# A change to a kernel

A Trainium2 kernel in raw Bass. Each change is traced through the code before it is run; then its result is given, and at the end why.

## The inputs

From the reference program:

~~~python
D_MODEL = 1024
BATCH = 1
SEQ = 1024
DEPTH = 1
DEC_BATCH = 8
DEC_SEQ = 8
PAST_LEN = 8192
PAGE_SIZE = 128
H_A = 4
DK_A = 128
DV_A = 128
CONV_A = 4
CHUNK_A = 64
H_B = 4
DH_B = 128
H_IDX = 8
D_IDX = 64
TOPK_MAX = 256
Q_BLOCK = 128
N_BUCKETS = 32
MAX_DIST = 2048
D_FF = 2816
CONV_F = 3
EPS = 1e-6
QKV_A = H_A * (2 * DK_A + DV_A)
IN_SIZES = (QKV_A, H_A, H_A, H_A * DV_A, 3 * H_B * DH_B, H_IDX * D_IDX, D_IDX, H_IDX, D_MODEL, D_MODEL)
IN_TOTAL = sum(IN_SIZES)
kernel_name = 'hybrid_deltanet_dsa_convffn_step'
_drawn_inputs = setup_inputs
def setup_inputs(seed: int = 0) -> dict:
    key = jax.random.key(seed)
    ks = jax.random.split(key, 32)
    f32 = jnp.float32
    n_pages = PAST_LEN // PAGE_SIZE
    n_used = DEC_BATCH * n_pages
    n_pool = n_used + n_used // 4
    def nrm(k, shape, scale):
        return jax.random.normal(k, shape, f32) * scale
    page_table = jax.random.permutation(ks[0], n_pool)[:n_used].reshape(DEC_BATCH, n_pages).astype(jnp.int32)
    dt = jnp.exp(jax.random.uniform(ks[13], (DEPTH, H_A), f32, math.log(1e-3), math.log(1e-1)))
    return {
        'x_prompt': nrm(ks[1], (BATCH, SEQ, D_MODEL), 1.0),
        'x_sample': nrm(ks[2], (DEC_BATCH, DEC_SEQ, D_MODEL), 1.0),
        'cache_k': nrm(ks[3], (DEPTH, n_pool, PAGE_SIZE, H_B, DH_B), 1.0),
        'cache_v': nrm(ks[4], (DEPTH, n_pool, PAGE_SIZE, H_B, DH_B), 1.0),
        'cache_idx_k': nrm(ks[5], (DEPTH, n_pool, PAGE_SIZE, D_IDX), 1.0),
        'state_a_conv': nrm(ks[6], (DEPTH, DEC_BATCH, CONV_A - 1, QKV_A), 1.0),
        'state_a_rec': nrm(ks[7], (DEPTH, DEC_BATCH, H_A, DK_A, DV_A), 0.1),
        'state_ffn_conv': nrm(ks[8], (DEPTH, DEC_BATCH, CONV_F - 1, 2 * D_FF), 1.0),
        'page_table': page_table,
        'w_in': nrm(ks[9], (DEPTH, D_MODEL, IN_TOTAL), D_MODEL ** -0.5),
        'conv_a_w': nrm(ks[10], (DEPTH, CONV_A, QKV_A), CONV_A ** -0.5),
        'a_log': jnp.log(jax.random.uniform(ks[11], (DEPTH, H_A), f32, 1.0, 16.0)),
        'dt_bias': dt + jnp.log(-jnp.expm1(-dt)),
        'norm_a_g': 1.0 + nrm(ks[12], (DEPTH, DV_A), 0.02),
        'w_proj_a': nrm(ks[14], (DEPTH, H_A * DV_A, D_MODEL), (H_A * DV_A) ** -0.5),
        'w_proj_b': nrm(ks[15], (DEPTH, H_B * DH_B, D_MODEL), (H_B * DH_B) ** -0.5),
        'w_out': nrm(ks[16], (DEPTH, D_MODEL, D_MODEL), D_MODEL ** -0.5),
        'rel_bias': nrm(ks[17], (N_BUCKETS, H_B), 0.5),
        'norm1_g': 1.0 + nrm(ks[18], (DEPTH, D_MODEL), 0.02),
        'norm2_g': 1.0 + nrm(ks[19], (DEPTH, D_MODEL), 0.02),
        'w_up': nrm(ks[20], (DEPTH, D_MODEL, 2 * D_FF), D_MODEL ** -0.5),
        'conv_f_w': nrm(ks[21], (DEPTH, CONV_F, 2 * D_FF), CONV_F ** -0.5),
        'conv_f_b': nrm(ks[22], (DEPTH, 2 * D_FF), 0.02),
        'w_down': nrm(ks[23], (DEPTH, D_FF, D_MODEL), D_FF ** -0.5),
        'final_g': 1.0 + nrm(ks[24], (D_MODEL,), 0.02),
    }
def setup_inputs(seed=0):
    import zlib
    import numpy as np
    out = dict(_drawn_inputs(seed))
    spreads = {}
    factors = {'norm_a_g': 8.0, 'norm2_g': 2.807, 'conv_f_b': 4.082, 'final_g': 8.119, 'rel_bias': 3.41}
    for name, (base, spread) in spreads.items():
        noise = np.random.default_rng([zlib.crc32(name.encode()), seed]).standard_normal(out[name].shape)
        drawn = base * np.exp(spread * noise) if base else spread * noise
        out[name] = __import__('jax').numpy.asarray(drawn.astype(out[name].dtype))
    for name, factor in factors.items():
        out[name] = (out[name] * factor).astype(out[name].dtype)
    return out
~~~

## The kernel

This version passes the check below. Parts that the changes do not touch are left out, as marked.

~~~python
from contextlib import ExitStack
import numpy as np
import concourse.bass as bass
from concourse import mybir
F32 = mybir.dt.float32
F32R = mybir.dt.float32r
BF16 = mybir.dt.bfloat16
I32 = mybir.dt.int32
U32 = mybir.dt.uint32
ALU = mybir.AluOpType
ACT = mybir.ActivationFunctionType
AX = mybir.AxisListType
# ... lines 13 to 39 left out
PR_Z, PR_Q, PR_K, PR_GA, PR_GB, PR_N = 12, 16, 20, 24, 32, 40
# ... lines 41 to 103 left out
def program(nc, a, o, s):
    with ExitStack() as ctx:
# ... lines 106 to 110 left out
        def sem(name):
            phase.append(nc.alloc_semaphore(name))
            return phase[-1]
# ... lines 114 to 118 left out
        def sems(name, n):
            return [sem(f"{name}{k}") for k in range(n)]
        base = sb("base", BASE)
# ... lines 122 to 170 left out
        STG = [at(stg + b * T, T) for b in range(4)]
# ... lines 172 to 224 left out
        SUMSQ, RN1, PARTS = STG[2], STG[3], STG[1]
        assert top[0] <= ARENA, top[0]
        own_a, own_v, own_g, s_const = lasting("own_act"), lasting("own_dve"), lasting("own_pool"), lasting("consts_in")
        s_wix, s_x, s_wsm, s_wixg = sems("idx_weights_in", 4), sems("x_in", 4), sem("small_weights_in"), sem("idx_weights_scaled")
        s_sq, s_sqa1, s_sqmm, s_ln1 = sem("squares"), sem("squares_added"), sem("squares_summed"), sem("squares_log")
        s_std, s_xn, s_sel = sem("deviation"), sem("normed"), sem("selector")
        s_full, s_free = sems("pp_full", 2), sems("pp_free", 2)
# ... lines 232 to 234 left out
        s_pt, s_pix, s_pg = sem("page_table_in"), sem("page_rows"), sems("pages_in", 4)
        s_ktp, s_kte, s_dot, s_dotp = sem("kt_psum"), sems("kt_out", 2), sems("dots_done", 2), sems("dots_psum", 2)
        s_rle, s_cmb, s_sce = sems("relu_out", 2), sems("combined", 2), sem("scores_out")
        s_nk, s_nke = sem("new_scores_psum"), sem("new_scores_out")
        s_load, _, s_sto = sems("weights_in", 2), None, sems("stored", 4)
        s_vps, s_vst, s_vo = sem("v_psum"), sems("v_staged", 2), sems("v_stored", 2)
        s_qks, s_qkp, s_qke, s_qso = sem("qk_sample_in"), sem("qk_sample_psum"), sem("qk_sample_out"), sem("qk_sample_stored")
        s_ptr, s_lists, s_ltp, s_idx = sem("page_rows_in"), sem("lists"), sem("lists_psum"), sem("indices")
        s_lg, s_rpe, s_rpu = sem("prompt_dots"), sems("prompt_relu", 2), sems("prompt_relu_used", 2)
        s_seek, s_cnt, s_low, s_flip = sem("candidates"), sem("candidates_counted"), sem("candidate_too_high"), sem("bits_to_flip")
        s_thr, s_side = sem("thresholds"), sem("sides")
        s_kgi, s_kgm, s_kgu = sems("keys_in", 2), sems("keys_times_queries", 2), sems("keys_summed", 2)
        N_SEEK = BITS + 1
        s_qbc = sems("queries_in", 2)
        s_ci, s_cv, s_cva, s_cvo = sems("conv_in", 3), sem("conv_done"), sem("conv_silu"), sems("conv_stored", 4)
# ... lines 250 to 294 left out
        def thirds_out(act, out, b, func):
            act.activation(out[:, 0:2 * THIRD].rearrange("p (g n) -> p g n", n=THIRD),
                           PP[b][:, 0:1024].rearrange("p (g n) -> p g n", n=512)[:, :, 0:THIRD], func)
            return act.activation(out[:, 2 * THIRD:T], PP[b][:, 1024:1024 + T - 2 * THIRD], func)
# ... lines 299 to 301 left out
        with nc.Block() as block:
            @block.sync
            def _(sp):
# ... lines 305 to 313 left out
                sp.wait_ge(s_free[1], 3)
# ... lines 315 to 317 left out
                with sp.Fori(0, N_A // 2) as i:
                    for b in range(2):
                        for c in range(4):
                            sp.wait_ge(s_free[c % 2], i * 4 + (U0[c % 2] + 2 * b + c // 2 + 1))
                            sp.dma_start(s["PR"][bass.ds(i * 8 + (4 * b + c), 1), :, :].rearrange("o p n -> p (o n)"),
                                         STG[c]).then_inc(s_sto[c], 16)
# ... lines 324 to 328 left out
                sp.dma_start(QKS, s["PR"][PR_Q:PR_Q + 8, :, SEQ:T].rearrange("c p t -> p c t")).then_inc(s_qks, 16)
# ... lines 330 to 341 left out
                for g in range(16):
                    c = g % 4
                    sp.wait_ge(s_gat, g + 1)
                    sp.dma_start(s["PR"][PR_GA + g], STG[c]).then_inc(s_sto[c], 16)
# ... lines 346 to 390 left out
            def _(pe):
                pe.wait_ge(s_const, 32)
                uses = [0, 0]
                def project(b, K, weights, rhs, used=None):
                    n = uses[b] if used is None else used
                    if used is not None or n:
                        pe.wait_ge(s_free[b], n)
# ... lines 398 to 426 left out
                pe.wait_ge(s_free[0], uses[0])
# ... lines 428 to 433 left out
                pe.wait_ge(s_free[0], uses[0])
# ... lines 435 to 467 left out
                pe.wait_ge(s_free[1], uses[1])
# ... lines 469 to 535 left out
                for b in range(2):
                    pe.wait_ge(s_free[b], uses[b])
# ... lines 538 to 541 left out
                    for hh in range(2):
                        last = pe.transpose(BK[7][:, (2 * n + hh) * NS:(2 * n + hh + 1) * NS],
                                            LST[name][0:NS, hh * P:(hh + 1) * P], ident[0:NS, 0:NS])
                last.then_inc(s_ltp, 1)
                def norm_sums(n):
                    pe.wait_ge(s_sqa, n + 1)
                    if n:
                        pe.wait_ge(s_nrt, n)
                    for half in range(2):
                        last = pe.matmul(BK[6 + half], C("ONES"), SQ[n % 4][:, half * 512:(half + 1) * 512], start=True, stop=True)
                    last.then_inc(s_nmp, 1)
                pe.wait_ge(s_idx, 1)
                for g in range(GATES_FIRST, 16):
                    gate_chunk(g)
                    if 0 <= g - ROOT_AFTER < NORMED:
                        norm_sums(g - ROOT_AFTER)
            @block.scalar
            def _(act):
                own = Own(act, own_a)
                act.dma_start(const, a["CONST"]).then_inc(s_const, 16)
                act.dma_start(vec, a["VEC"]).then_inc(s_const, 16)
                for k in range(KD):
                    act.wait_ge(s_x[k // 2], 16)
                    if k >= 2:
                        act.wait_ge(s_sqa1, max(1, k - 2))
                    act.activation(STG[k % 2], X[:, k, :], ACT.Square).then_inc(s_sq, 1)
                act.wait_ge(s_sqmm, 1)
                act.wait_ge(s_const, 32)
                act.activation(STG[0][:, 0:SEQ], psum[:, 3072:4096], ACT.Ln, scale=1.0 / DM, bias=eps).then_inc(s_ln1, 1)
                act.wait_ge(s_sqmm, 2)
                act.activation(STG[0][:, SEQ:T], BK[6][:, 0:NS], ACT.Ln, scale=1.0 / DM, bias=eps).then_inc(s_ln1, 1)
                act.wait_ge(s_ln1, 2)
                act.activation(RN1, STG[0], ACT.Exp, scale=-0.5).then_inc(s_std, 1)
                act.wait_ge(s_full[0], 3)
                thirds_out(act, PARTS, 0, ACT.Copy).then_inc(s_free[0], 1)
                act.wait_ge(s_sm, 1)
                act.activation(smw[:, 0:NT, :], BK[6][:, 0:NT * 16].rearrange("p (t c) -> p t c", c=16), ACT.Copy)
                act.activation(smw[0:NS, NT, :], BK[6][0:NS, NT * 16:(NT + 1) * 16], ACT.Copy)
                act.activation(smw[:, NT + 1, :], BK[6][:, (NT + 1) * 16:(NT + 2) * 16], ACT.Copy).then_inc(s_smc, 1)
                with act.Fori(0, 8) as j:
                    for g in range(4):
                        for bb in range(2):
                            act.wait_ge(s_cmb[bb], j * 4 + g)
                            act.wait_ge(s_dotp[bb], j * 4 + (g + 1))
                            act.activation(RL[bb], BK[2 + bb], ACT.Relu).then_inc(s_rle[bb], 1)
                u = 0
                for i in TILES:
                    L = P * (i + 1)
                    for h in range(HI):
                        if u >= 2:
                            act.wait_ge(s_rpu[u % 2], u // 2)
                        act.wait_ge(s_lg, u + 1)
                        act.activation(RP[u % 2][:, 0:L], psum[:, 1024 * (u % 4):1024 * (u % 4) + L], ACT.Relu,
                                       scale=wabs[:, i, h:h + 1]).then_inc(s_rpe[u % 2], 1)
                        u += 1
                def chunk_out(n):
                    b = n % 2
# ... lines 599 to 605 stand in the diff
                        act.wait_ge(s_vo[t % 2], 16 * (t // 2))
                    act.wait_ge(s_vps, t + 1)
                    act.activation(VST[t % 2][0:n, :], BK[6 + t % 2][0:n, :], ACT.Copy).then_inc(s_vst[t % 2], 1)
                def sample_qk_out(b):
                    act.wait_ge(s_vo[b], 16 * (5 - b))
                    act.wait_ge(s_qkp, b + 1)
                    act.activation(VST[b][0:NS, :], BK[6 + b][0:NS, :], ACT.Copy).then_inc(s_qke, 1)
                def projection_out(n):
                    if n < 4 * N_A:
                        chunk_out(n)
                    elif n < 4 * N_A + NT + 1:
                        values_out(n - 4 * N_A)
                    else:
                        sample_qk_out(n - 4 * N_A - NT - 1)
                def gate_out(g):
                    act.wait_ge(s_sto[g % 4], 16 * (N_A + g // 4))
                    act.wait_ge(s_gp, g + 1)
                    thirds_out(act, STG[g % 4], g % 2, ACT.Sigmoid).then_inc(s_gat, 1)
                def count(step):
                    act.wait_ge(s_seek, step + 1)
                    for i in TILES:
                        last = act.activation(SEEN[i], SCP[i], ACT.Sign, scale=SIGN[:, i:i + 1],
                                              bias=CAND[:, i:i + 1], accum_out=CNT[:, i:i + 1])
                    last.then_inc(s_cnt, 1)
                n = 0
                for step in range(N_SEEK):
                    count(step)
                    for n in range(out_by(step), out_by(step + 1)):
                        projection_out(n)
                for n in range(out_by(N_SEEK), N_OUT):
                    projection_out(n)
                act.wait_ge(s_thr, 1)
                for i in TILES:
                    act.activation(SCP[i], SCP[i], ACT.Sign, scale=-1.0, bias=CAND[:, i:i + 1],
                                   accum_out=CNT[:, i:i + 1]).then_inc(s_side, 1)
                def silu(n):
                    act.wait_ge(s_cv, n + 2)
                    act.activation(CV[n % 4], CV[n % 4], ACT.Silu).then_inc(s_cva, 1)
                    if n < NORMED:
                        if n >= 4:
                            act.wait_ge(s_qkn, n - 3)
                        if n == 3:
                            act.wait_ge(s_qso, 32)
                        act.wait_ge(s_cva, n + 1)
                        act.activation(SQ[n % 4], CV[n % 4], ACT.Square).then_inc(s_sqa, 1)
                def root(n):
                    act.wait_ge(s_nmp, n + 1)
                    act.activation(SQ[n % 4], psum[:, 3072:4096], ACT.Ln, bias=eps).then_inc(s_nrt, 1)
                    act.wait_ge(s_nrt, n + 1)
                    act.activation(SQ[n % 4], SQ[n % 4], ACT.Exp, scale=-0.5).then_inc(s_nme, 1)
                for g in range(GATES_FIRST):
                    gate_out(g)
                silu(0)
                silu(1)
                for g in range(GATES_FIRST, 16):
                    gate_out(g)
                    if 0 <= g - ROOT_AFTER < NORMED:
# ... lines 663 to 667 left out
            def _(dve):
# ... lines 669 to 678 left out
                for k in range(KD):
                    dve.wait_ge(s_wix[k // 2], 16)
                    dve.tensor_scalar(WIX[:, k, :], WIX[:, k, :], V("g1", k), None, ALU.mult).then_inc(s_wixg, 1)
                    if k:
# ... lines 683 to 685 left out
                        dve.tensor_tensor(SUMSQ, STG[0] if k == 1 else SUMSQ, STG[k % 2], ALU.add).then_inc(s_sqa1, 1)
                dve.tensor_reduce(SEL, ident.rearrange("p (g r) -> p r g", g=4)[:, 0:16, :], AX.X, ALU.add).then_inc(s_sel, 1)
                dve.wait_ge(s_std, 1)
                def index_out(c):
# ... lines 690 to 696 left out
                    dve.tensor_tensor(out[:, 2 * THIRD:T], PP[b][:, 1024:1024 + T - 2 * THIRD], RN1[:, 2 * THIRD:T], ALU.mult).then_inc(s_free[b], 1)
# ... lines 698 to 709 left out
                dve.wait_ge(s_free[0], 2)
                dve.wait_ge(s_free[1], 3)
# ... lines 712 to 1019 left out
        BUFS = ["KC", "VC", "R", "D", "GM", "ATT", "BM", "BL0", "BL1", "TI", "UI", "YS", "KBG", "KDC", "VB", "NW", "QD", "VN"]
        TILE = [{n: take(HD) for n in BUFS} for _ in range(2)]
        TILE.append(TILE[0])
        SMALL = [{n: at(take(8), 8) for n in ("GB", "GC", "EX", "GD", "BG")} for _ in range(2)]
        SMALL.append(SMALL[0])
        ST = [at(take(HD), HD) for _ in range(2)]
        OSQ, OZ, ORT, ORN = [[at(TILE[0]["KC"] + (2 * n + b) * T, T) for b in range(2)] for n in range(4)]
        assert 8 * T <= len(BUFS) * HD
        EQ = at(TILE[1]["KC"], N_BUCKETS * P).rearrange("p (m n) -> p m n", m=N_BUCKETS)
        EQR = at(TILE[1]["KC"] + N_BUCKETS * P, N_BUCKETS * P).rearrange("p (m n) -> p m n", m=N_BUCKETS)
        assert 2 * N_BUCKETS * P <= len(BUFS) * HD
        GBJ = at(take(DEC_B * H), DEC_B * H)
        ELS = at(take(DEC_B * H), DEC_B * H)
        KDM = [at(take(HD), HD) for _ in range(2)]
        assert top[0] <= ARENA, top[0]
        s_qkv, s_in = sems("tile_pair_in", 4), sem("tile_pairs_in")
        s_si, s_cvs, s_cvsa, s_coa = sem("sample_conv_in"), sem("sample_conv"), sem("sample_silu"), sem("conv_state_stored")
        s_bkt, s_eq, s_eqr, s_eqd = sem("buckets"), sem("buckets_one_hot"), sem("buckets_biased"), sem("bias_summed")
        s_ort = sems("out_norm_root", 2)
        s_qkn, s_nrt, s_sqa, s_nmp, s_nme = sem("sample_normed"), sem("sample_root"), sem("sample_squares"), sem("sample_sums"), sem("sample_norm")
        s_gexp, s_gabs, s_gate, s_s0 = sem("decay_rate"), sem("gate_abs"), sem("gates"), sem("sample_state_in")
        LEV = [6, 6, 2]
        def stages(lev):
            mid = [(f"y{k}", f"u{k}", f"turn{k}") if k < lev else (f"y{k}", f"u{k}") for k in range(1, lev + 1)]
            return {
                "pe": ["cols", "rows", "beta", "kk", "qk", "kt", "t0", "y1", "vt"] +
                      [n for p in mid for n in p][1:] + ["nw"] + (["ws"] if lev < 6 else []) + ["vn", "o", "s"],
                "dve": ["gb", "cols", "gd", "sub", "min", "st", "bg", "stg", "bm", "u0", "gu", "att", "qd", "kbg", "kd", "vb"] +
                       [f"u{k}" for k in range(1, lev + 1)] + ["s"],
                "act": ["kc", "vc", "ex", "exd", "gm", "er", "t0"] +
                       [n for k in range(1, lev) for n in (f"y{k}", f"turn{k}")] + [f"y{lev}", "nw"] +
                       (["ws"] if lev < 6 else []) + ["vn", "o"],
                "pool": [f"bl{k}" for k in range(lev + 1)] + (["sg"] if lev == 6 else []),
            }
        STAGES = [stages(lev) for lev in LEV]
        DONE = [{e: sem(f"tile{x}_{e}") for e in ("pe", "dve", "act", "pool")} for x in range(3)]
        def await_stage(eng, x, who, stage, i=0):
            st = STAGES[x][who]
            eng.wait_ge(DONE[x][who], i * len(st) + (st.index(stage) + 1))
        def done(x, who, ins):
            ins.then_inc(DONE[x][who], 1)
        def shapes(x):
            n = P if x < 2 else NS
            B = {k: at(v, HD) for k, v in TILE[x].items()}
            mat = {k: v[0:n, 0:H * n].rearrange("p (h i) -> p h i", h=H) for k, v in B.items()}
            tok = {k: v[0:n, :].rearrange("p (h d) -> p h d", h=H) for k, v in B.items()}
            feat = {k: v[:, 0:H * n].rearrange("p (h i) -> p h i", h=H) for k, v in B.items()}
            bank = [BK[(4 * x if x < 2 else 0) + k] for k in range(4)]
            pm = [b[0:n, 0:H * n].rearrange("p (h i) -> p h i", h=H) for b in bank]
            pt = [b[0:n, :].rearrange("p (h d) -> p h d", h=H) for b in bank]
            pf = [b[:, 0:H * n].rearrange("p (h i) -> p h i", h=H) for b in bank]
            return n, mat, tok, feat, bank, pm, pt, pf
        def over_heads(m, n):
            return m.unsqueeze(1).to_broadcast([n, H, n])
        def over_dims(col, n):
            return col.unsqueeze(2).to_broadcast([n, H, DH])
        state = ST[0].rearrange("p (h e) -> p h e", h=H)
# ... lines 1077 to 1083 stand in the diff
            @block.sync
            def _(sp):
                sp.dma_start(SIN, s["PR"][0:A_CH, :, SEQ:T].rearrange("c p t -> p c t")).then_inc(s_si, 16)
                sp.dma_start(SAS, a["SA"]).then_inc(s_si, 16)
                for i in range(4):
                    sp.dma_start(QKV[:, :, 2 * P * i:2 * P * (i + 1)],
                                 s["PR"][0:A_CH, :, 2 * P * i:2 * P * (i + 1)].rearrange("c p t -> p c t")).then_inc(s_qkv[i], 16)
                sp.dma_start(S0, a["S0"]).then_inc(s_s0, 16)
                sp.wait_ge(s_cvs, 1)
                sp.dma_start(o["COA"], COAS).then_inc(s_coa, 16)
                for i in range(4):
                    sp.wait_ge(s_qkv[i], 16)
                    sp.sem_inc(s_in, 1)
                sp.wait_ge(s_coa, 16)
                await_stage(sp, 1, "dve", "s", 3)
                sp.dma_start(o["REC"], state).then_inc(s_rec, 16)
                sp.wait_ge(s_sns, DEC_B)
                sp.dma_start(o["RECS"], S0).then_inc(s_rec, 16)
                for h in range(H):
                    if h >= 2:
                        sp.wait_ge(s_on[h % 2], h // 2)
                    sp.dma_start(OZ[h % 2], s["PR"][PR_Z + h]).then_inc(s_z[h % 2], 16)
                sp.wait_ge(s_rec, 32)
            @block.gpsimd
            def _(pool):
                own = Own(pool, own_g, counts["pool"])
                def blocks_of_level(x, lev, i):
                    n, mat, _, _, _, _, _, _ = shapes(x)
                    await_stage(pool, x, "dve", "bm", i)
                    if lev == 2:
                        await_stage(pool, x, "dve", "u0", i)
                    elif lev > 2:
                        await_stage(pool, x, "pe", f"y{lev - 2}", i)
                    done(x, "pool", pool.tensor_tensor(mat[f"BL{lev % 2}"], mat["BM"], over_heads(C(f"L{lev}", n, n), n), ALU.mult))
                with pool.Fori(0, NT // 2) as i:
                    for lev in range(LEV[0] + 1):
                        for x in range(2):
                            blocks_of_level(x, lev, i)
                    for x in range(2):
                        if x == 0:
                            pool.wait_ge(DONE[1]["dve"], i * len(STAGES[1]["dve"]))
                        else:
                            await_stage(pool, 0, "dve", "s", i)
                        await_stage(pool, x, "act", "ex", i)
                        done(x, "pool", pool.tensor_tensor(decayed, state, over_dims(SMALL[x]["EX"][:, 4:8], P), ALU.mult))
                for lev in range(LEV[2] + 1):
                    blocks_of_level(2, lev, 0)
                pool.wait_ge(s_eq, 1)
                def biased(h):
                    if h:
                        pool.wait_ge(s_eqd, h)
                    pool.tensor_tensor(EQR, EQ, V("rb", h * N_BUCKETS, N_BUCKETS).unsqueeze(2).to_broadcast([P, N_BUCKETS, P]),
                                       ALU.mult).then_inc(s_eqr, 1)
                biased(0)
                biased(1)
                pool.wait_ge(s_els, 1)
                await_stage(pool, 2, "pe", "o")
# ... lines 1141 to 1147 left out
            def _(pe):
# ... lines 1149 to 1316 left out
                for h in range(H):
                    b = h % 2
                    pe.wait_ge(s_osq[b], h // 2 + 1)
# ... lines 1320 to 1325 left out
            def _(act):
# ... lines 1327 to 1335 left out
                act.activation(QKV[:, :, SEQ:T], CVS.rearrange("p c b t -> p c (b t)"), ACT.Silu).then_inc(s_cvsa, 1)
# ... lines 1337 to 1342 left out
                def loads(x, i, cols, cols_v):
                    _, _, _, feat, _, _, _, _ = shapes(x)
                    alone(act)
                    done(x, "act", act.activation(feat["KC"], cols, ACT.Copy))
                    done(x, "act", act.activation(feat["VC"], cols_v, ACT.Copy))
# ... lines 1348 to 1355 left out
                    done(x, "act", act.activation(mat["GM"], mat["D"], ACT.Exp))
                    await_stage(act, x, "dve", "sub", i)
                    done(x, "act", act.activation(feat["R"], pf[1], ACT.Exp))
                def copy_out(x, i, stage, dst, src, scale=1.0):
                    await_stage(act, x, "pe", stage, i)
                    if stage == "o":
                        alone(act)
                    done(x, "act", act.activation(dst, src, ACT.Copy, scale=scale))
                act.wait_ge(s_qkn, 1)
                with act.Fori(0, NT // 2) as i:
                    for x in range(2):
                        act.wait_ge(DONE[1]["pe"], i * len(STAGES[1]["pe"]))
                        act.wait_ge(DONE[x]["dve"], i * len(STAGES[x]["dve"]))
                        act.wait_ge(s_in, i + 1)
                        tile = bass.ds(i * 2 * P + x * P, P)
                        loads(x, i, QKV[:, H:2 * H, tile], QKV[:, 2 * H:3 * H, tile])
                    for x in range(2):
                        exponents(x, i)
                    for x in range(2):
                        _, mat, _, feat, _, pm, _, pf = shapes(x)
                        copy_out(x, i, "t0", mat["TI"], pm[1])
                    for lev in range(1, LEV[0] + 1):
                        for x in range(2):
                            _, mat, _, _, _, pm, _, _ = shapes(x)
                            copy_out(x, i, f"y{lev}", mat["YS"], pm[0])
                        if lev < LEV[0]:
                            for x in range(2):
                                _, mat, _, _, _, pm, _, _ = shapes(x)
                                copy_out(x, i, f"turn{lev}", mat["TI"], pm[1])
                    for x in range(2):
                        _, _, _, feat, _, _, _, pf = shapes(x)
                        copy_out(x, i, "nw", feat["NW"], pf[3], -1.0)
                    for x in range(2):
                        _, _, tok, feat, _, _, pt, pf = shapes(x)
                        copy_out(x, i, "vn", tok["VN"], pt[0])
                        copy_out(x, i, "o", OA[:, :, bass.ds(i * 2 * P + x * P, P)], pf[1])
                x = 2
                for y in range(2):
                    act.wait_ge(DONE[y]["pe"], 4 * len(STAGES[y]["pe"]))
                    act.wait_ge(DONE[y]["dve"], 4 * len(STAGES[y]["dve"]))
                _, mat, tok, feat, _, pm, pt, pf = shapes(x)
                loads(x, 0, QKV[:, H:2 * H, SEQ:T], QKV[:, 2 * H:3 * H, SEQ:T])
                exponents(x, 0)
                act.wait_ge(s_elp, 1)
                act.activation(ELS, BK[7][:, 0:DEC_B * H], ACT.Exp).then_inc(s_els, 1)
                copy_out(x, 0, "t0", mat["TI"], pm[1])
                copy_out(x, 0, "y1", mat["YS"], pm[0])
                copy_out(x, 0, "turn1", mat["TI"], pm[1])
                copy_out(x, 0, "y2", mat["YS"], pm[0])
                copy_out(x, 0, "nw", feat["NW"], pf[3], -1.0)
                copy_out(x, 0, "ws", feat["YS"], pf[0])
                copy_out(x, 0, "vn", tok["VN"], pt[1])
                copy_out(x, 0, "o", OA[:, :, SEQ:T], pf[2])
                await_stage(act, x, "act", "o")
                act.wait_ge(s_sns, DEC_B)
                for h in range(H):
                    b = h % 2
# ... lines 1413 to 1420 stand in the diff
                    act.activation(ORT[b], PP[b][:, 0:T], ACT.Ln, scale=1.0 / DH, bias=eps).then_inc(s_ort[b], 1)
                    act.wait_ge(s_ort[b], h // 2 + 1)
                    act.activation(ORN[b], ORT[b], ACT.Exp, scale=-0.5).then_inc(s_one[b], 1)
            @block.vector
            def _(dve):
                own = Own(dve, own_v, counts["dve"])
                own(dve.tensor_tensor(G, smw[:, 0:NT + 1, 12:16], V("dtb", 0, H).unsqueeze(1).to_broadcast([P, NT + 1, H]), ALU.add))
                own.settle()
                dve.scalar_tensor_tensor(out=GT1, in0=G, scalar=-1.0, in1=G, op0=ALU.mult, op1=ALU.max).then_inc(s_gabs, 1)
                dve.wait_ge(s_gabs, 1)
                own(dve.tensor_scalar(G, G, 0.0, None, ALU.max))
                dve.wait_ge(s_gexp, 2)
                own.settle()
                own(dve.tensor_tensor(G, G, GT1, ALU.add))
                own.settle()
                own(dve.scalar_tensor_tensor(out=G, in0=G, scalar=-1.0, in1=EXPA.unsqueeze(1).to_broadcast([P, NT + 1, H]),
                                             op0=ALU.mult, op1=ALU.mult))
                dve.wait_ge(s_si, 32)
                own(dve.tensor_copy(CIS.rearrange("p c b t -> p (c b) t")[:, :, 3:11], SIN.rearrange("p c (b t) -> p (c b) t", t=DEC_T)))
                own(dve.tensor_copy(CIS.rearrange("p c b t -> p (c b) t")[:, :, 0:3], SAS.rearrange("p c (b t) -> p (c b) t", t=3)))
                own.settle()
                own(dve.tensor_copy(COAS[:, :, 3:27].rearrange("p c (b t) -> p c b t", t=3), CIS[:, :, :, 8:11]))
                taps = V("wa", 0, 4 * A_CH).rearrange("p (c j) -> p c j", j=4)
                for j in range(4):
                    w = taps[:, :, j:j + 1].unsqueeze(3).to_broadcast([P, A_CH, DEC_B, DEC_T])
                    own(dve.tensor_tensor(CVT if j else CVS, CIS[:, :, :, j:j + DEC_T], w, ALU.mult))
                    if j:
                        own.settle()
                        own(dve.tensor_tensor(CVS, CVS, CVT, ALU.add))
                        own.settle()
                own(dve.memset(state, 0.0))
                last = dve.tensor_copy(GBJ[0:NS, :].rearrange("p (b h) -> p b h", h=H), C("BEQ", NS)[:, 0:DEC_B].unsqueeze(2).to_broadcast([NS, DEC_B, H]))
                last.then_inc(s_cvs, 1)
                dve.wait_ge(s_cvs, 1)
                gbj = GBJ[0:NS, :].rearrange("p (b h) -> p b h", h=H)
                dve.tensor_tensor(gbj, gbj, G[0:NS, NT, :].unsqueeze(1).to_broadcast([NS, DEC_B, H]), ALU.mult).then_inc(s_gbj, 1)
                dve.wait_ge(s_nme, 1)
                dve.wait_ge(s_cvsa, 1)
                dve.tensor_tensor(QKV[:, 0:NORMED, SEQ:T], QKV[:, 0:NORMED, SEQ:T], SQS[1].rearrange("p (c t) -> p c t", t=NS),
                                  ALU.mult).then_inc(s_qkn, 1)
                dve.wait_ge(s_qkn, 1)
                own.settle()
                def gate_columns(x, i, tile):
                    sm, n = SMALL[x], shapes(x)[0]
                    done(x, "dve", dve.tensor_scalar(sm["GB"][0:n, :].rearrange("p (k h) -> p k h", h=H),
                                                     GATES[0:n, :, tile, :].rearrange("p k o h -> p k (o h)"), 1.0, None, ALU.mult))
                def decays(x, i):
                    n, mat, tok, feat, bank, pm, pt, pf = shapes(x)
                    sm = SMALL[x]
                    await_stage(dve, x, "pe", "cols", i)
                    done(x, "dve", dve.tensor_copy(sm["GC"][0:n, :], bank[0][0:n, 0:2 * H]))
                    await_stage(dve, x, "dve", "cols", i)
                    done(x, "dve", dve.tensor_tensor(sm["GD"][0:n, 0:H], sm["GC"][0:n, H:2 * H], sm["GC"][0:n, 0:H], ALU.subtract))
                    await_stage(dve, x, "pe", "rows", i)
                    done(x, "dve", dve.tensor_tensor(mat["D"], pm[1][0:n], sm["GC"][0:n, 0:H].unsqueeze(2).to_broadcast([n, H, n]), ALU.subtract))
                    await_stage(dve, x, "dve", "sub", i)
                    done(x, "dve", dve.tensor_scalar(mat["D"], mat["D"], 0.0, None, ALU.min))
# ... lines 1478 to 1530 left out
                        first_inverse(x, i)
                    for x in range(2):
                        attention(x, i, QKV[:, 0:H, bass.ds(i * 2 * P + x * P, P)])
                    for x in range(2):
                        keys(x, i)
                    for x in range(2):
                        values(x, i)
                    for lev in range(1, LEV[0] + 1):
                        for x in range(2):
                            doubling(x, i, lev)
                    for x in range(2):
                        await_stage(dve, x, "pe", "s", i)
                        await_stage(dve, x, "pool", "sg", i)
                        done(x, "dve", dve.tensor_tensor(state, decayed, shapes(x)[6][2], ALU.add))
                own(dve.memset(BKT, 0.0))
                n0 = own.n
                with dve.Fori(0, N_BUCKETS - 1) as m:
                    dve.wait_ge(own_v, m + n0)
                    dve.scalar_tensor_tensor(out=BKT, in0=dist_t, scalar=const[:, bass.ds(m + C_AT["THR"], 1)], in1=BKT,
                                             op0=ALU.is_ge, op1=ALU.add).then_inc(own_v, 1)
                own.n = n0 + N_BUCKETS - 1
                dve.tensor_scalar(MNG, dist_t, 0.0, NEG, ALU.is_lt, ALU.mult).then_inc(s_bkt, 1)
                x = 2
                n, mat, tok, feat, bank, pm, pt, pf = shapes(x)
                for y in range(2):
                    for e in ("pe", "act", "dve"):
                        dve.wait_ge(DONE[y][e], 4 * len(STAGES[y][e]))
                gate_columns(x, 0, slice(NT, NT + 1))
                decays(x, 0)
                couplings(x, 0)
                first_inverse(x, 0)
                attention(x, 0, QKV[:, 0:H, SEQ:T])
                keys(x, 0)
                values(x, 0)
                dve.wait_ge(s_bkt, 1)
                dve.tensor_tensor(EQ, BKT.unsqueeze(1).to_broadcast([P, N_BUCKETS, P]),
                                  C("THR")[:, N_BUCKETS:2 * N_BUCKETS].unsqueeze(2).to_broadcast([P, N_BUCKETS, P]), ALU.is_equal).then_inc(s_eq, 1)
                def sum_bias(h):
                    dve.wait_ge(s_eqr, h + 1)
                    dve.tensor_reduce(SBI.rearrange("p (h n) -> p h n", h=H)[:, h, :], EQR.rearrange("p m n -> p n m"), AX.X,
                                      ALU.add).then_inc(s_eqd, 1)
                doubling(x, 0, 1)
                doubling(x, 0, 2)
                sum_bias(0)
                sum_bias(1)
                await_stage(dve, x, "dve", "kd")
                dve.wait_ge(s_coa, 16)
                for b in range(DEC_B + 2):
                    if b < DEC_B:
                        if b >= 2:
                            dve.wait_ge(s_sps, b - 1)
                        dve.tensor_scalar(KDM[b % 2][0:NS, :], at(TILE[x]["KDC"], HD)[0:NS, :], C("BEQ", NS)[:, b:b + 1], None,
                                          ALU.mult).then_inc(s_kdm[b % 2], 1)
                    if b >= 2:
                        k = b - 2
                        dve.wait_ge(s_sps, k + 1)
                        dve.wait_ge(s_s0d, k + 1)
# ... lines 1588 to 1594 stand in the diff
                    dve.tensor_tensor(OA[:, h, :], OA[:, h, :], ORN[b], ALU.mult).then_inc(s_on[b], 1)
                    if h in (0, 1):
                        sum_bias(h + 2)
                dve.wait_ge(s_eqd, H)
                for f in range(2):
                    lgv = lgs.rearrange("p (q f h) -> p f q h", f=2, h=H)[:, f]
                    own(dve.scalar_tensor_tensor(out=lgv, in0=lgv, scalar=ASCALE, in1=SBI.rearrange("p (h f q) -> p f q h", h=H, f=2)[:, f],
                                                 op0=ALU.mult, op1=ALU.add))
                    own.settle()
                    own(dve.tensor_tensor(lgv, lgv, MNG.rearrange("p (f q) -> p f q", f=2)[:, f].unsqueeze(2).to_broadcast([P, NS, H]), ALU.add))
                for b in range(2):
                    dve.wait_ge(s_on[b], 2)
                counts["dve"] = own.n
        end_phase()
        top[0] = work2
        QF = at(take(H * T), H * T).rearrange("p (h t) -> p h t", h=H)
        KF = at(take(H * T), H * T).rearrange("p (h t) -> p h t", h=H)
        bias_at, v_at = take(H * SEQ), take(NT * HD)
        BIAS = at(bias_at, H * SEQ).rearrange("p (h j) -> p h j", h=H)
        VT = at(v_at, NT * HD).rearrange("p (t n) -> p t n", n=HD)
        VSN = at(take(HD), HD)
        VG = [at(take(4096), 4096).rearrange("p (n d) -> p n d", d=HD) for _ in range(2)]
        ISC2 = [at(take(8), 8, I32) for _ in range(2)]
        PDM2 = at(take(4), 4)
        LG = [at(take(REV), REV) for _ in range(3)]
        PTB = [at(take(SEQ), SEQ).rearrange("p (k n) -> p k n", n=P) for _ in range(2)]
        NM, RS = at(take(6), 6), at(take(6), 6)
        SPT = at(take(HD), HD)
        PNT = at(take(H * NS), H * NS)
        SRW = TOPK + DEC_T
        SR = at(take(H * SRW), H * SRW)[0:NS, :].rearrange("p (h k) -> p h k", h=H)
        TOES, HOT = LG[0:2], LG[2]
        RELB = at(take(H), H)
        lo = slice(0, NS)
        NX = at(take(H * NS), H * NS)[lo, :].rearrange("p (h b t) -> p h b t", h=H, b=DEC_B)
        BN = at(take(H * 64), H * 64)[lo, :].rearrange("p (h t m) -> p h t m", h=H, t=DEC_T)
        BNR = at(take(H * DEC_T), H * DEC_T)[lo, :].rearrange("p (h t) -> p h t", h=H)
        DQ = at(take(DEC_T), DEC_T)[lo, :]
        SM4 = at(take(8), 8)[lo, :]
        SVR = [at(take(2 * P), 2 * P) for _ in range(2)]
        HEAD_ROW = ident.rearrange("p (h r) -> p h r", r=NS // 2)[:, :, 0]
        assert top[0] <= ARENA, top[0]
        s_rel, s_qkf, s_toep, s_toc, s_toe = sem("bias_rows_in"), sem("q_k_in"), sem("bias_psum"), sem("bias_row"), sems("bias_row_stored", 2)
        s_bt, s_kps, s_nd = sem("bias_and_values_in"), sem("k_stored"), sem("new_dots")
        s_srp, s_sx, s_se, s_sp = sem("sample_rows"), sem("sample_shifted"), sem("sample_exp"), sem("sample_probs")
        s_ptp, s_pt2, s_nv, s_nvc = sem("sample_probs_psum"), sem("sample_probs_by_key"), sem("new_values"), sem("new_values_out")
        s_vgi, s_vgu = sems("values_in", 2), sems("values_used", 2)
        s_lgp, s_lgr, s_mx, s_ex, s_pn = sem("logits_psum"), sem("logits_read"), sem("maximum"), sem("exp_done"), sem("probs")
        s_tp, s_tc, s_ov, s_oc = sem("probs_transposed"), sem("probs_by_key"), sem("out_psum"), sem("out_copied")
        s_svz, s_svp, s_sve, s_svd = sem("sample_rows_cleared"), sem("sample_row_values"), sem("sample_rows_out"), sem("sample_values_by_dim")
        STEPS = [(i, h) for i in range(NT) for h in range(H)]
        NU = len(STEPS)
        with nc.Block() as block:
            @block.sync
            def _(sp):
                sp.dma_start(HOT[0:N_BUCKETS, :], a["HOT"]).then_inc(s_rel, 16)
                sp.dma_start(RELB[0:N_BUCKETS, :], a["RELB"]).then_inc(s_rel, 16)
                sp.dma_start(QF, s["PR"][PR_Q:PR_Q + H].rearrange("c p t -> p c t")).then_inc(s_qkf, 16)
# ... lines 1653 to 1760 left out
            def _(act):
                for h in range(H):
# ... lines 1763 to 1765 left out
                    act.activation(TOES[h % 2], PP[h % 2][:, 0:REV], ACT.Copy).then_inc(s_toc, 1)
# ... lines 1767 to 1769 left out
                act.activation(SPT, BK[0], ACT.Copy)
                act.activation(PNT[0:NS, :], BK[1][0:NS, 0:H * NS], ACT.Copy).then_inc(s_pt2, 1)
                act.wait_ge(s_nv, 1)
                act.activation(OB[:, :, SEQ:T], BK[7][:, 0:H * NS].rearrange("p (h q) -> p h q", h=H), ACT.Copy).then_inc(s_nvc, 1)
                for u in range(NU + 2):
# ... lines 1775 to 1780 left out
                    if 1 <= u <= NU:
# ... lines 1782 to 1788 left out
                        act.activation(SVR[v % 2], BK[7][:, 0:2 * P], ACT.Copy).then_inc(s_sve, 1)
# ... lines 1790 to 1793 left out
                        act.activation(PTB[v % 2].rearrange("p k n -> p (k n)")[:, 0:L], psum[:, 2048:2048 + L], ACT.Copy).then_inc(s_tc, 1)
                    if u >= 2:
# ... lines 1796 to 1798 left out
                        act.activation(OB[:, h, i * P:(i + 1) * P], BK[6][:, 0:P], ACT.Copy).then_inc(s_oc, 1)
# ... lines 1800 to 1903 left out
        with ExitStack() as stage:
# ... lines 1905 to 1934 left out
            s_raw, s_sgi, s_mg = sems("merge_weights_in", 4), sems("gates_in", 2), sem("merged")
            s_x1 = sems("x_again", 4)
            s_mf, s_me = sems("merge_full", 2), sems("merge_free", 2)
# ... lines 1938 to 1941 left out
            s_wu, s_wh, s_wl = sems("up_weights_in", 2), sems("up_weights_high", 2), sems("up_weights_low", 2)
            s_f, s_e = sems("up_full", 2), sems("up_free", 2)
            s_sf, s_cg, s_cvv, s_sl, s_h, s_ho = sem("ffn_state_in"), sems("gate_conv", 2), sems("value_conv", 2), sems("gate_silu", 2), sems("hidden", 2), sems("hidden_stored", 2)
# ... lines 1945 to 1952 left out
            with nc.Block() as block:
# ... lines 1954 to 2057 left out
                def _(act):
                    def high_merge(w):
# ... lines 2060 to 2063 left out
                        act.activation(WPP[0][w % 2], raw_chunk(w), ACT.Copy).then_inc(s_mwh, 1)
                    def high_input(k):
                        act.activation(INP[0][:, k, :], OAB[:, k, :], ACT.Copy).then_inc(s_ih, 1)
                    def high_weights(b, chunk):
                        for half in range(2):
                            act.wait_ge(s_wu[half], chunk * 16 + 16)
                            act.activation(WUP[0][b][:, 4 * half:4 * half + 4, :], WU[half], ACT.Copy).then_inc(s_wh[half], 1)
# ... lines 2071 to 2075 left out
                    def high_tokens(k):
# ... lines 2077 to 2080 left out
                        act.activation(XP[0][:, k, :], X1[:, k, :], ACT.Copy, scale=V("g2", k)).then_inc(s_xh, 1)
# ... lines 2082 to 2111 left out
                    def gate_silu(i, b, more):
# ... lines 2113 to 2118 left out
                        act.activation(CVG[b], CVG[b], ACT.Silu, bias=vec[:, bass.ds(i * 2 + (VEC["bf"] + b), 1)]).then_inc(s_sl[b], 1)
# ... lines 2120 to 2238 left out
        with ExitStack() as stage:
# ... lines 2240 to 2247 left out
            s_hi, s_wd = sems("hidden_in", 5), sems("down_weights_in", 2)
            s_hh, s_hl, s_wh, s_wl, s_used = sems("hidden_high", 2), sems("hidden_low", 2), sems("down_high", 2), sems("down_low", 2), sems("parts_used", 2)
            s_f, s_e = sems("down_full", 2), sems("down_free", 2)
            s_q, s_s, s_r, s_y, s_yo = sems("squares3", 2), sems("squares_added3", 2), sem("norm3"), sem("y"), sem("y_stored")
            with nc.Block() as block:
# ... lines 2253 to 2300 left out
                def _(act):
                    def high(r, k):
                        b = k % 2
                        act.wait_ge(s_used[b], r * HALF + k // 2)
                        act.activation(WDP[0][b], WD[k // HALF][:, k % HALF, :], ACT.Copy).then_inc(s_wh[b], 1)
                        act.activation(HP[0][b], HH[:, k, :], ACT.Copy).then_inc(s_hh[b], 1)
# ... lines 2307 to 2443 left out
~~~

## The check

Each version is built for the chip and then run in the instruction-level simulator with its race detector on. The run must end, and the outputs must be finite and agree with the reference within bounds. A version can fail by a data race, a semaphore race, a deadlock, NaN or inf, wrong values, a read of memory that it has not written, or a refusal by the build. The simulator fills memory that was never written with NaN and refuses most reads of bytes that still belong to an earlier tile.

## Change 1, to the kernel above

~~~diff
--- before.py
+++ after.py
@@ -599,7 +599,7 @@
                     if n >= 4:
                         act.wait_ge(s_sto[n % 4], 16 * (n // 4))
                     act.wait_ge(s_full[b], U0[b] + n // 2 + 1)
-                    thirds_out(act, STG[n % 4], b, ACT.Copy).then_inc(s_free[b], 1)
+                    thirds_out(act, STG[n % 4], b, ACT.Silu if PR_Z <= n < PR_Q else ACT.Copy).then_inc(s_free[b], 1)
                 def values_out(t):
                     n = P if t < NT else NS
                     if t >= 2:
@@ -1077,7 +1077,7 @@
         decayed = ST[1].rearrange("p (h e) -> p h e", h=H)
         s_kdm, s_kdu, s_sps, s_sns = sems("keys_by_batch", 2), sems("keys_by_batch_used", 2), sem("states_psum"), sem("states_new")
         s_gbj, s_els, s_elp, s_s0d = sem("decay_by_batch"), sem("decay_exp"), sem("decay_psum"), sem("states_decayed")
-        s_rec, s_z, s_zs = sem("states_stored"), sems("z_in", 2), sems("z_silu", 2)
+        s_rec, s_z = sem("states_stored"), sems("z_in", 2)
         s_osq, s_onp, s_one = sems("out_squares", 2), sems("out_norm_psum", 2), sems("out_norm", 2)
         s_on = sems("out_normed", 2)
         with nc.Block() as block:
@@ -1413,8 +1413,6 @@
                     if h >= 2:
                         act.wait_ge(s_onp[b], h // 2)
                     act.activation(OSQ[b], OA[:, h, :], ACT.Square).then_inc(s_osq[b], 1)
-                    act.wait_ge(s_z[b], 16 * (h // 2 + 1))
-                    act.activation(OZ[b], OZ[b], ACT.Silu).then_inc(s_zs[b], 1)
                     if h >= 2:
                         act.wait_ge(s_on[b], h // 2)
                     act.wait_ge(s_onp[b], h // 2 + 1)
@@ -1588,7 +1586,10 @@
                         dve.tensor_tensor(S0[:, k, :, :], S0[:, k, :, :], BK[4 + k % 2].rearrange("p (h e) -> p h e", h=H), ALU.add).then_inc(s_sns, 1)
                 for h in range(H):
                     b = h % 2
-                    dve.wait_ge(s_zs[b], h // 2 + 1)
+                    if h == 0:
+                        await_stage(dve, x, "act", "o")
+                    dve.wait_ge(s_osq[b], h // 2 + 1)
+                    dve.wait_ge(s_z[b], 16 * (h // 2 + 1))
                     own(dve.scalar_tensor_tensor(out=OA[:, h, :], in0=OA[:, h, :], scalar=V("gn"), in1=OZ[b], op0=ALU.mult, op1=ALU.mult))
                     dve.wait_ge(s_one[b], h // 2 + 1)
                     own.settle()
~~~

### Trace

1. Hunks in order.
 - `chunk_out`: `thirds_out` into `STG[n % 4]` takes `ACT.Silu` for 12 <= n < 16, else `ACT.Copy`. It touches PP[b], STG and `s_free[b]`.
 - Semaphores: `s_zs` is dropped and `s_z` kept.
 - Scalar out-norm loop: the wait on `s_z[b]` and the in-place Silu on `OZ[b]` go.
 - Vector out-norm loop: the wait on `s_zs[b]` becomes three: stage "o" of tile 2 (at h == 0 only), `s_osq[b]`, and `s_z[b]`.

2. Does n in `chunk_out` name the row of PR that later supplies z? The store writes row `i * 8 + (4 * b + c)` from `STG[c]`, after `s_free[c % 2]` reaches `i * 4 + (U0[c % 2] + 2 * b + c // 2 + 1)`. For n = 12: i = 1, b = 1, c = 0, giving U0[0] + 7. The scalar side waits for `U0[b] + n // 2 + 1` = U0[0] + 7 fills and frees in the same count. For n = 15: c = 3, U0[1] + 8, again equal. So STG[0..3] with Silu lands in rows 12 to 15, which are `PR_Z + h` for h = 0..3.

3. Could another reader want raw z? The printed reads of PR are 0:A_CH (the conv and SIN; the 12 channels of QKV_A), `PR_Q:PR_Q + 8` = 16..23, PR_Q again for QF, and `PR_Z + h`. None but the last meets rows 12 to 15. The deciding lines for any further reader are left out; no printed read conflicts.

4. Does Silu commute with what followed? Formerly PP was copied to STG, stored, loaded to OZ, and then given Silu with no scale or bias. No multiplication stood between, so the function sees the same pre-activation, now from PSUM. The gates go the same way: `thirds_out(act, STG[g % 4], g % 2, ACT.Sigmoid)`. The Trainium skill's ScalarE page allows SBUF or PSUM operands whichever table is read. Silu may need a switch of table set, which costs time; the compiler places the loads.

5. `thirds_out` still issues two activations with the increment on the second, as with Copy. STG reuse keeps `s_sto[n % 4]` at 16 * (n // 4): for n = 12 that is 48, three earlier stores of that slot. Nothing in the ordering moved there.

6. Who now orders the square of OA against the vector multiply that overwrites `OA[:, h, :]`? The removed `s_zs` increment came from a scalar instruction behind the Square. The new `s_osq[b]` wait sits on the Square itself, for h // 2 + 1: h = 0 slot 0 at 1, h = 1 slot 1 at 1, h = 2 slot 0 at 2, h = 3 slot 1 at 2. Each value is reached only when that head's Square has completed.

7. Are OA's own writes visible to the vector engine? They are the scalar "o" copies. `await_stage(dve, x, "act", "o")` with x = 2, i = 0 waits for the last entry of that tile's list, and the vector engine had already waited for all the "act" stages of tiles 0 and 1. The name x is still 2 at that point in the printed vector code.

8. Is OZ full before its read? `s_z[b]` at 16 * (h // 2 + 1) needs the full 16 per load. The second load on slot b is issued only after `s_on[b]` >= 1, so two loads never share the count in flight. Refill for h = 2 against the h = 0 read: the OZ read is followed by `own.settle()` and then the multiply that increments `s_on[0]`, so the read is finished when the load starts.

9. The scalar engine lost the `s_z` wait. Did that shield OSQ, ORT or ORN, which alias tile 0 buffers at 2n + b multiples of T? It still waits `s_sns` >= DEC_B before the loop, and `s_onp` and `s_on` before reuse. ORT is written from PP after `s_onp[b]`; none of these bytes is OZ.

10. Can the added waits make a cycle? Vector h = 0 needs Square 0, load 0 and `s_one[0]`; Square 0 needs stage "o", raised by the scalar engine's own copies, and `s_sns`, already issued by the vector loop above. Scalar h = 2 needs `s_onp[0]` >= 1, then `s_on[0]` >= 1, which vector h = 0 gives. Load 2 needs the same. Vector h = 2 then needs `s_osq[0]` = 2, available before that scalar wait on `s_on`. No ring closes.

11. Is `s_osq` safe with a second waiter? The tensor engine waits on it too; only the scalar engine's in-order Squares increment it, and it is never cleared in view. A threshold of 1 always means Square 0 or 1 of that slot, even if the count has run on to 2.

12. Weighing: the riskiest access is the vector overwrite of `OA[:, h, :]`, closed by `dve.wait_ge(s_osq[b], h // 2 + 1)`; the OZ read is closed by the `s_z[b]` wait. No fault is found, so the forecast is a pass, with left-out uses of row 12..15 the remaining doubt.

Verdict before the run: it passes the check (chance of passing: 90 in 100).

### Result

The version passed the check. It also gave the right result on a Trainium2 chip.

## Why change 1 passed

A near version failed with a data race:

~~~text
RaceCondition: Single-core race (core 0)
WRITE(base) without proper synchronization with prior op READ(base) which is Activation instruction #647, but this WRITE is only synchronized with Activation instructions through #646.
Prior Instruction I-4998 : ACT Activation wait:S[states_new]>=8 out=[dt.float32@rest_set+17264:[[37999, 128], [1, 1088]]] in=[dt.float32@base_set+6297:[[15001, 128], [1, 1088]], 0, 1, 0] func=ActivationFunctionType.Square  update:S[out_squares0]++1
[cut]
~~~

From that version to this one:

~~~diff
--- before.py
+++ after.py
@@ -1589,4 +1589,5 @@
                     if h == 0:
                         await_stage(dve, x, "act", "o")
+                    dve.wait_ge(s_osq[b], h // 2 + 1)
                     dve.wait_ge(s_z[b], 16 * (h // 2 + 1))
                     own(dve.scalar_tensor_tensor(out=OA[:, h, :], in0=OA[:, h, :], scalar=V("gn"), in1=OZ[b], op0=ALU.mult, op1=ALU.mult))
~~~

The fragile place is `OA[:, h, :]`. The scalar engine reads it in `act.activation(OSQ[b], OA[:, h, :], ACT.Square).then_inc(s_osq[b], 1)`, and the vector engine then overwrites it in place. Before the change, the wait on `s_zs[b]` ordered the two indirectly: the Silu that raised it was issued behind the Square on the scalar engine. Moving Silu to `chunk_out` removes that increment. The `s_z[b]` wait shows only that the load of z has landed; it says nothing about the Square.

The line `dve.wait_ge(s_osq[b], h // 2 + 1)` restores the order directly, because its increment is attached to the Square.

The near version lacks exactly that line. Its message names a WRITE(base) not synchronized with a READ(base) by a Square that updates `out_squares0`, covered only through Activation #646 while the read is #647. The writer is cut from the message; it is likely the vector `scalar_tensor_tensor` for h = 0, where the stage "o" wait covers the copies before the Square but not the Square itself. The rule comes from the message and the code: a write after another engine's read must be ordered behind that read, here by a wait that covers it.

The Silu rows also agree: n = 12 to 15 are stored at `PR_Z + h`.

The trace in hindsight. Step 6 decided it: the `s_osq[b]` wait sits on the Square, with thresholds 1, 1, 2, 2. Step 7 correctly gives the stage "o" wait the narrower job of showing the copies finished. Steps 3 and 8 lean on left-out lines: other readers of rows 12 to 15, and the body of `own.settle()`. The pass settles both for the simulator, and the chip run gave the right result.

To carry over. When work is moved away and its semaphore goes with it, list every earlier access on that engine which the old wait covered indirectly, and check that each one is still covered, as by a new wait, before the buffer is overwritten in place.
